# A change to a kernel

A Trainium2 kernel in raw Bass. Each change is traced through the code before it is run; then its result is given, and at the end why.

## The inputs

From the reference program:

~~~python
D_MODEL = 1024
BATCH = 1
SEQ = 512
DEPTH = 1
HEAD_DIM = 64
FOX_HEADS = 8
SB_HEADS = 8
FOX_WIDTH = FOX_HEADS * HEAD_DIM
SB_WIDTH = SB_HEADS * HEAD_DIM
MIX_WIDTH = FOX_WIDTH + SB_WIDTH
IN_COLS = 3 * FOX_WIDTH + FOX_HEADS + 3 * SB_WIDTH
Q_BLOCK = 128
FORGET_BIAS_INIT = 3.0
N_EXPERTS = 32
TOP_K = 4
D_FF = D_MODEL
SWIGLU_LIMIT = 7.0
SWIGLU_ALPHA = 1.702
EXPERT_BLOCK = 128
NORM_EPS = 1e-5
kernel_name = "hybrid_fox_stickbreak_moe_layer"
_drawn_inputs = setup_inputs
def setup_inputs(seed: int = 0) -> dict:
    key = jax.random.key(seed)
    ks = jax.random.split(key, 16)
    f32 = jnp.float32
    nrm = lambda k, shp, s: jax.random.normal(k, shp, f32) * s
    return {
        "x": nrm(ks[0], (BATCH, SEQ, D_MODEL), 1.0),
        "attn_norm_g": 1.0 + nrm(ks[1], (D_MODEL,), 0.02),
        "w_in": nrm(ks[2], (D_MODEL, IN_COLS), D_MODEL ** -0.5),
        "b_forget": FORGET_BIAS_INIT + nrm(ks[3], (FOX_HEADS,), 0.1),
        "fox_out_g": 1.0 + nrm(ks[4], (FOX_WIDTH,), 0.02),
        "sb_out_g": 1.0 + nrm(ks[5], (SB_WIDTH,), 0.02),
        "w_out": nrm(ks[6], (MIX_WIDTH, D_MODEL), MIX_WIDTH ** -0.5),
        "ffn_norm_g": 1.0 + nrm(ks[7], (D_MODEL,), 0.02),
        "w_router": nrm(ks[8], (D_MODEL, N_EXPERTS), D_MODEL ** -0.5),
        "b_router": nrm(ks[9], (N_EXPERTS,), 0.01),
        "w_gate_up": nrm(ks[10], (N_EXPERTS, D_MODEL, 2 * D_FF), D_MODEL ** -0.5),
        "b_gate_up": nrm(ks[11], (N_EXPERTS, 2 * D_FF), 0.01),
        "w_down": nrm(ks[12], (N_EXPERTS, D_FF, D_MODEL), D_FF ** -0.5),
        "b_down": nrm(ks[13], (N_EXPERTS, D_MODEL), 0.01),
        "final_norm_g": 1.0 + nrm(ks[14], (D_MODEL,), 0.02),
    }
def setup_inputs(seed=0):
    import zlib
    import numpy as np
    out = dict(_drawn_inputs(seed))
    spreads = {}
    factors = {'b_gate_up': 8.0, 'b_down': 8.0, 'final_norm_g': 2.881}
    for name, (base, spread) in spreads.items():
        noise = np.random.default_rng([zlib.crc32(name.encode()), seed]).standard_normal(out[name].shape)
        drawn = base * np.exp(spread * noise) if base else spread * noise
        out[name] = __import__('jax').numpy.asarray(drawn.astype(out[name].dtype))
    for name, factor in factors.items():
        out[name] = (out[name] * factor).astype(out[name].dtype)
    return out
~~~

## The kernel

This version passes the check below. Parts that the changes do not touch are left out, as marked.

~~~python
from contextlib import ExitStack
import concourse.bass as bass
from concourse import mybir
P = 128
D = 1024
SEQ = 512
NT = SEQ // P
KD = D // P
HEADS = 8
DH = 64
GW = HEADS * DH
NE = 32
TOPK = 4
FF = 1024
BLK = 104
FEW = 64
# ... lines 17 to 19 left out
SCALE = 1.0 / DH ** 0.5
# ... lines 21 to 32 left out
AX = mybir.AxisListType
# ... lines 34 to 37 left out
def hybrid_layer(nc, x, attn_norm_g, w_in, b_forget, fox_out_g, sb_out_g, w_out, ffn_norm_g,
                 w_router, b_router, w_gate_up, b_gate_up, w_down, b_down, final_norm_g, out):
    ctx = ExitStack()
    with ctx:
        def sb(name, shape, dt=F32):
            return ctx.enter_context(nc.sbuf_tensor(name, shape, dt))
        def sem(name):
            return ctx.enter_context(nc.semaphore(name))
        h2_rows = nc.dram_tensor("h2_rows", [SEQ + P, D], F32, kind="Internal").ap()
# ... lines 47 to 49 left out
        xres = sb("xres", [P, NT, D])
# ... lines 51 to 65 left out
        bd_tmp = part(rows_buf[:], NT, D)
        gu_rows = part(rows_buf[:, 0:1024], 2, 512)
        colsT = part(cols_buf[:], KD, SEQ)
        h2 = part(cols_buf[:], NT, D)
# ... lines 70 to 77 left out
        onehot = part(big[:, 4096:4608], NT, TOPK, NE)
        onehot_g = part(big[:, 4608:5120], NT, TOPK, NE)
        gT = big[0:NE, 5120:5632]
        bdown_sb = big[0:NE, 5632:6656]
# ... lines 82 to 91 left out
        logits = part(big[:, 11264:11392], NT, NE)
        maskf = part(big[:, 11392:11520], NT, NE)
        w_r = part(big[:, 11520:11776], KD, NE)
        sel = part(big[:, 2048:2048 + NT * BLK], NT, BLK)
        ident = sb("ident", [P, P])
# ... lines 97 to 99 left out
        before = sb("before", [P, P], BF16)
# ... lines 101 to 106 left out
        br_b = sb("br_b", [P, NE])
        bgu = sb("bgu", [P, NE, 16])
        ssq = sb("ssq", [P, 16])
        rstd = sb("rstd", [P, 16])
        msq = sb("msq", [P, 16])
        sq = sb("sq", [P, 2, SEQ])
        sqsum = sb("sqsum", [P, SEQ])
        zf = xg_f[:, 0, :]
        lf = xg_f[:, 1, :]
        negc_sb = xg_f[:, 2, :]
        nmax = sb("nmax", [P, 32])
        rsum = sb("rsum", [P, 32])
# ... lines 119 to 125 stand in the diff
        maskb = sb("maskb", [P, NT, NE], BF16)
        gate_et = sb("gate_et", [P, NE * NT])
        rank_et = sb("rank_et", [P, NE * NT])
        counts = sb("counts", [P, NE])
        extra = sb("extra", [P, NE])
        onesrow = sb("onesrow", [P, NE])
        onescol = sb("onescol", [P, 2])
        cumx = sb("cumx", [P, NE])
        iota = sb("iota", [P, P])
# ... lines 135 to 147 left out
        padsel = sb("padsel", [BLK, 1])
        idx_next = sb("idx_next", [BLK, 1], I32)
        idx_now = sb("idx_now", [BLK, 1], I32)
        gate_next = sb("gate_next", [BLK, 1])
# ... lines 152 to 157 stand in the diff
        f_in = sem("f_in")
        bgu_in = sem("bgu_in")
        r_in = sem("r_in")
        bdown_in = sem("bdown_in")
# ... lines 162 to 165 left out
        h2_out = sem("h2_out")
# ... lines 167 to 199 left out
        bd_copied = sem("bd_copied")
        op_done = sem("op_done")
        x1_ready = sem("x1_ready")
        ss1 = sem("ss1")
        h2_ready = sem("h2_ready")
        h2t_done = sem("h2t_done")
        h2t_read = sem("h2t_read")
        rt_done = sem("rt_done")
        gl_ready = sem("gl_ready")
        mask_ready = sem("mask_ready")
        rank_done = sem("rank_done")
        gate_ready = sem("gate_ready")
        gt_done = sem("gt_done")
        gt_read = sem("gt_read")
        bd_done = sem("bd_done")
        acc_ready = sem("acc_ready")
# ... lines 216 to 237 left out
        rt_read = sem("rt_read")
        msq_ready = sem("msq_ready")
        root_ready = sem("root_ready")
        y0_ready = sem("y0_ready")
# ... lines 242 to 247 left out
        OFF_F = 3 * GW
        OFF_B = OFF_F + HEADS
        mix_cols = [OFF_B, OFF_B + GW, OFF_B + 2 * GW, 0, GW, 2 * GW]
        def mix_source(n):
            if n < 6:
                return w_in[:, mix_cols[n]:mix_cols[n] + GW].rearrange("(k p) c -> p k c", p=P)
            r = GW if n == 6 else 0
            return w_out[r:r + GW, :].rearrange("(k p) c -> p k c", p=P)
        def mix_tile(n):
            return part(ring[:, n % MIX_SLOTS, :], *((KD, 512) if n < 6 else (4, D)))
        def gu_tile(q):
            return part(ring[:, q, :], KD, 512)
        def down_tile(h):
# ... lines 261 to 266 stand in the diff
        def prob_tile(u):
            return wk[:, 4 + u % 2, :] if u < 32 else wk[:, u % 4, :]
        block = ctx.enter_context(nc.Block())
        @block.sync
        def _(sp):
            xv = x[0].rearrange("(t p) d -> p t d", p=P)
            for t in range(NT):
                sp.dma_start(xres[:, t, :], xv[:, t, :]).then_inc(x_in[t], 16)
# ... lines 275 to 315 left out
        def _(pool):
            chain = [0]
            def link(ins):
                chain[0] += 1
                ins.then_inc(pstep, 1)
                pool.wait_ge(pstep, chain[0])
            def tri(dst, keep, fill, op, step, mult, width=P):
                link(nc.gpsimd.memset(dst, keep))
                return nc.gpsimd.affine_select(out=dst, in_=dst, compare_op=op, fill=fill, base=0,
                                               pattern=[[step, width]], channel_multiplier=mult)
            tri(ident[:], 0.0, 1.0, ALU.not_equal, -1, 1).then_inc(consts, 1)
            nc.gpsimd.memset(zrow, 0.0).then_inc(zero_ok, 1)
            nc.gpsimd.memset(onescol[:], 1.0).then_inc(consts, 1)
# ... lines 329 to 335 left out
            nc.gpsimd.iota(iota[:], [[1, P]], base=0, channel_multiplier=0,
                           allow_small_or_imprecise_dtypes=True).then_inc(consts, 1)
            nc.gpsimd.iota(padrow[:], [[1, 1]], base=SEQ, channel_multiplier=1,
                           allow_small_or_imprecise_dtypes=True).then_inc(consts, 1)
            nc.gpsimd.iota(info[:, :, 0], [[P, NT]], base=0, channel_multiplier=1,
                           allow_small_or_imprecise_dtypes=True).then_inc(consts, 1)
            nc.gpsimd.iota(item_f[:], [[1, NI]], base=0, channel_multiplier=0,
# ... lines 343 to 349 left out
            for c in range(NPAIR):
# ... lines 351 to 353 left out
                if c % 4 == 0:
                    ins = nc.gpsimd.tensor_copy(sqsum[:], sq[:, c % 2, :])
                else:
                    ins = nc.gpsimd.tensor_tensor(sqsum[:], sqsum[:], sq[:, c % 2, :], ALU.add)
                ins.then_inc(sq_summed, 1)
                pool.wait_ge(sq_summed, c + 1)
            def pause(c):
                nc.gpsimd.tensor_tensor(pausing[:, c:c + 1], onesrow[0:1, 0:1], onesrow[0:1, 0:1], ALU.add
                                        ).then_inc(paused, 1)
            def gather():
# ... lines 364 to 378 stand in the diff
            with pool.Fori(0, n_items) as i:
                pool.wait_ge(paused, i * 2 + 1)
                pool.wait_ge(idx_ready, i + 2)
# ... lines 382 to 384 left out
                pool.wait_ge(y0_ready, i + (NT + 1))
# ... lines 386 to 388 left out
                pool.indirect_dma_start(out=acc_rows, out_offset=bass.IndirectOffsetOnAxis(ap=idx_now[:, 0:1], axis=0),
                                        in_=ysb, in_offset=None, compute_op=ALU.add).then_inc(scattered, 16)
            pool.wait_ge(scattered, n_items * 16 + 16)
        @block.scalar
        def _(act):
            chain = [0]
            def link(ins):
                chain[0] += 1
                ins.then_inc(astep, 1)
                act.wait_ge(astep, chain[0])
            root_count = [0]
            def root(col, n):
                c = slice(col, col + n)
                root_count[0] += 1
                act.wait_ge(msq_ready, root_count[0])
                link(nc.scalar.activation(msq[:, c], msq[:, c], ACT.Ln))
                nc.scalar.activation(rstd[:, c], msq[:, c], ACT.Exp, scale=0.5).then_inc(root_ready, 1)
# ... lines 406 to 415 left out
            act.dma_start(br_b[:], b_router.rearrange("(a h) -> a h", a=1).to_broadcast([P, NE])).then_inc(r_in, 16)
            act.wait_ge(zero_ok, 1)
            act.dma_start(h2_rows[SEQ:SEQ + P, :], zrow).then_inc(pads_out, 16)
            for t in range(NT):
                act.wait_ge(x_in[t], 16)
                nc.scalar.activation(rows[:, t, :], xres[:, t, :], ACT.Square, accum_out=ssq[:, t:t + 1]).then_inc(ssx, 1)
                root(t, 1)
# ... lines 423 to 438 left out
            def read_proj(n):
# ... lines 440 to 442 left out
                if g in (2, 5):
                    dst = v_sb[:, c, (GW if g == 2 else 0):(GW if g == 2 else 0) + GW]
                    ins = nc.scalar.copy(dst, ps[:, :])
                else:
                    slot = {0: 0, 1: 4, 3: 8, 4: 12}[g] + c
                    if g in (0, 3):
                        ins = nc.scalar.activation(qk[:, slot, :], ps[:, :], ACT.Copy, scale=SCALE)
                    else:
                        ins = nc.scalar.copy(qk[:, slot, :], ps[:, :])
                ins.then_inc(proj_read, 1)
# ... lines 453 to 464 left out
            def prob(u):
# ... lines 466 to 469 left out
                if g == 0:
                    nc.scalar.activation(p, p, ACT.Exp).then_inc(prob_ready, 1)
                else:
                    c = u - 32
                    nc.scalar.activation(p, p, ACT.Exp, scale=-1.0,
                                         bias=nmax[:, c:c + 1], accum_out=rsum[:, c:c + 1]).then_inc(prob_ready, 1)
            def copy_probT(u):
# ... lines 477 to 480 left out
                nc.scalar.copy(wk[:, 6 + u % 2, 0:w], pt_bank[u % 2][:, 0:w]).then_inc(probT_a, 1)
            def square(c):
# ... lines 483 to 485 left out
                nc.scalar.activation(sq[:, c % 2, :], pv_bank[c % 2][:, :], ACT.Square).then_inc(sq_ready, 1)
# ... lines 487 to 489 left out
            for n in range(NU // 2 + 3):
# ... lines 491 to 507 left out
                if n == 22:
                    root(4, 4)
            root(8, 4)
# ... lines 511 to 531 stand in the diff
            act.wait_ge(items_ready, 1)
            n_items = act.value_load(n_items_sb[0:1, 0:1], min_val=NE, max_val=NE + EXTRA_MAX)
            with act.Fori(0, n_items) as i:
                few = act.value_load(item_few[0:1, bass.ds(i, 1)], min_val=0, max_val=1)
# ... lines 536 to 539 left out
                with act.If(few):
                    for p in range(2):
                        act.wait_ge(rows_done, before_i * 2 + (p + 1))
                        nc.scalar.copy(gu_rows[:, p, :], pt_bank[p][:, :]).then_inc(rows_read, 1)
# ... lines 544 to 551 left out
                nc.scalar.activation(ysb[:, 0:512], pv_bank[0][0:BLK, :], ACT.Copy, scale=gate_now[:, 0:1]
                                     ).then_inc(y0_ready, 1)
            nc.scalar.preload_act_table_set("natural_log_exp_and_others")
            act.dma_start(fing, final_norm_g.rearrange("(a d) -> a d", a=1).to_broadcast([P, D])).then_inc(fing_in, 16)
            act.wait_ge(scattered, n_items * 16 + 16)
            for t in range(NT):
                act.dma_start(xres[:, t, :], acc_rows[t * P:(t + 1) * P, :]).then_inc(x_in[t], 16)
            for t in range(NT):
                act.wait_ge(x_in[t], 32)
                nc.scalar.activation(rows[:, t, :], xres[:, t, :], ACT.Square, accum_out=ssq[:, t:t + 1]).then_inc(ssf, 1)
                root(t, 1)
# ... lines 563 to 567 left out
        def _(dve):
            chain = [0]
            def link(ins):
                chain[0] += 1
                ins.then_inc(dstep, 1)
                dve.wait_ge(dstep, chain[0])
            rms_count = [0]
            def rms(col, n, width, src=None):
                c = slice(col, col + n)
                nc.vector.tensor_scalar(msq[:, c], ssq[:, c] if src is None else src, 1.0 / width, EPS, ALU.mult, ALU.add).then_inc(msq_ready, 1)
                rms_count[0] += 1
                dve.wait_ge(root_ready, rms_count[0])
                link(nc.vector.reciprocal(rstd[:, c], rstd[:, c]))
# ... lines 581 to 590 left out
            def read_bgu():
                dve.wait_ge(bgu_done, 1)
                nc.vector.tensor_copy(bgu[:].rearrange("p e c -> p c e"),
                                      pt_bank[0][:, :].rearrange("p (c e) -> p c e", e=NE)).then_inc(bgu_read, 1)
# ... lines 595 to 599 left out
            def forget_sum():
                dve.wait_ge(lf_abs, 1)
                link(nc.vector.scalar_tensor_tensor(out=lf, in0=zf, scalar=0.0, in1=lf, op0=ALU.max, op1=ALU.add))
                dve.wait_ge(consts, 13)
                nc.vector.tensor_tensor_scan(out=negc_sb, data0=onesrow[0:HEADS, 0:1].to_broadcast([HEADS, SEQ]),
                                             data1=lf, initial=0.0, op0=ALU.mult, op1=ALU.add).then_inc(negc_ready, 1)
            def arg(u):
                g, h, t = tile_of(u)
                w = (t + 1) * P
                if g == 0:
                    dve.wait_ge(softln, u + 1)
                    z = sc_bank[u % 2][:, 0:w]
                    link(nc.vector.scalar_tensor_tensor(out=wk[:, 2, 0:w], in0=z, scalar=0.0, in1=wk[:, u % 2, 0:w],
                                                        op0=ALU.max, op1=ALU.add))
                    link(nc.vector.tensor_tensor_scan(out=wk[:, 3, w - 1::-1], data0=onesrow[:, 0:1].to_broadcast([P, w]),
                                                      data1=wk[:, 2, w - 1::-1], initial=0.0,
                                                      op0=ALU.mult, op1=ALU.add))
                    if u >= 2:
                        dve.wait_ge(probT_done, u - 1)
                    nc.vector.tensor_tensor(wk[:, 4 + u % 2, 0:w], z, wk[:, 3, 0:w], ALU.subtract).then_inc(arg_ready, 1)
                else:
# ... lines 621 to 626 left out
                    nc.vector.tensor_tensor_reduce(out=prob_tile(u)[:, 0:w], in0=sc_bank[u % 2][:, 0:w],
                                                   in1=negc[:, h, 0:w], scale=-1.0, scalar=3e38, op0=ALU.add,
                                                   op1=ALU.min, accum_out=nmax[:, c:c + 1]).then_inc(arg_ready, 1)
            def copy_probT(u):
# ... lines 631 to 635 left out
                nc.vector.tensor_copy(wk[:, 6 + u % 2, 0:w], pt_bank[u % 2][:, 0:w]).then_inc(probT_v, 1)
            def scale_prob(u):
# ... lines 638 to 640 left out
                link(nc.vector.reciprocal(rinv[:, c:c + 1], rsum[:, c:c + 1]))
                nc.vector.tensor_scalar(prob_tile(u)[:, 0:w], prob_tile(u)[:, 0:w], rinv[:, c:c + 1], None, ALU.mult
                                        ).then_inc(scaled, 1)
            def read_y(c):
                dve.wait_ge(sq_ready, c + 1)
                k = (4 if c < 4 else 0) + c % 4
                nc.vector.tensor_scalar(yT[:, k, :], pv_bank[c % 2][:, :], g_mix[:, k:k + 1], None, ALU.mult
# ... lines 648 to 654 stand in the diff
                c = slice(half * 512, half * 512 + 512)
# ... lines 656 to 662 stand in the diff
                    read_bgu()
                    forget_z()
                for u in (2 * n - 2, 2 * n - 1):
                    if 32 <= u < NU:
# ... lines 667 to 672 left out
                for u in (2 * n - 2, 2 * n - 1):
                    if 0 <= u < 32:
                        copy_probT(u)
                if n >= 6 and (n - 6) % 4 == 0:
# ... lines 677 to 684 stand in the diff
                rms(12 + t, 1, D)
                nc.vector.tensor_scalar(h2[:, t, :], xres[:, t, :], rstd[:, 12 + t:13 + t], None, ALU.mult
                                        ).then_inc(h2_ready, 1)
            def read_h2t(t):
                for hf in range(2):
                    dve.wait_ge(h2t_done, 2 * t + hf + 1)
                    nc.vector.tensor_tensor(h2T[:, 4 * hf:4 * hf + 4, t * P:(t + 1) * P],
# ... lines 692 to 735 stand in the diff
                in1=pj_bank[0][:, 0:NT * NE].rearrange("p (t e) -> p t e", e=NE), op0=ALU.mult, op1=ALU.add))
            link(nc.vector.tensor_copy(counts[:], pj_bank[0][:, NT * NE:(NT + 1) * NE]))
            link(nc.vector.tensor_scalar(rel[:], rank_et[:, 0:NT], item_b[:, 0:1], None, ALU.subtract))
            nc.vector.tensor_copy(info[:, :, 2], gate_et[:, 0:NT]).then_inc(gu_used, 2)
            for t in range(NT):
                ins = nc.vector.tensor_scalar(sel[:, t, :], iota[:, 0:BLK], rel[:, t:t + 1], None, ALU.is_equal)
            ins.then_inc(sel_ready, 1)
            def read_idx():
                ps = pj_bank[0]
                nc.vector.tensor_copy(gate_next[:], ps[0:BLK, 2:3])
                link(nc.vector.tensor_scalar(padsel[:], ps[0:BLK, 1:2], 0.0, padrow[0:BLK, 0:1], ALU.is_equal, ALU.mult))
                nc.vector.tensor_tensor(idx_next[:], padsel[:], ps[0:BLK, 0:1], ALU.add).then_inc(idx_ready, 1)
            def read_xt():
                for hf in range(2):
                    ins = nc.vector.tensor_tensor(
                        xgT[:, 4 * hf:4 * hf + 4, :], pt_bank[hf][:, 0:4 * BLK].rearrange("p (k c) -> p k c", c=BLK),
                        g_ffn[:, 4 * hf:4 * hf + 4].rearrange("p (k a) -> p k a", a=1).to_broadcast([P, 4, BLK]),
                        ALU.mult)
# ... lines 754 to 761 stand in the diff
                                              op0=ALU.mult, op1=ALU.add))
            nc.vector.tensor_copy(few_before[:, 1:NE], few_sum[:, 0:NE - 1])
            link(nc.vector.tensor_scalar(extra[:], counts[:], float(BLK), None, ALU.is_gt))
            for b in range(2, MAXBLK):
                link(nc.vector.scalar_tensor_tensor(out=extra[:], in0=counts[:], scalar=float(b * BLK), in1=extra[:],
                                                    op0=ALU.is_gt, op1=ALU.add))
            link(nc.vector.tensor_tensor_scan(out=cumx[:], data0=onesrow[:], data1=extra[:], initial=0.0,
                                              op0=ALU.mult, op1=ALU.add))
            link(nc.vector.tensor_scalar(n_items_sb[:], cumx[0:1, NE - 1:NE], float(NE), None, ALU.add))
            cum_b = cumx[:].rearrange("p (a e) -> p a e", a=1).to_broadcast([P, NX, NE])
            ext_b = extra[:].rearrange("p (a e) -> p a e", a=1).to_broadcast([P, NX, NE])
            j_b = iota[:, 0:NX].rearrange("p (j a) -> p j a", a=1).to_broadcast([P, NX, NE])
            link(nc.vector.tensor_tensor(itemcmp, cum_b, j_b, ALU.is_le))
            link(nc.vector.tensor_tensor(itemcmp2, itemcmp, ext_b, ALU.mult))
            link(nc.vector.tensor_reduce(item_f[:, NE:NI], itemcmp, AX.X, ALU.add))
            link(nc.vector.tensor_scalar(item_f[:, NE:NI], item_f[:, NE:NI], float(NE - 1), None, ALU.min))
            link(nc.vector.tensor_reduce(cxj[:], itemcmp2, AX.X, ALU.add))
            link(nc.vector.tensor_tensor(cxj[:], iota[:, 0:NX], cxj[:], ALU.subtract))
            link(nc.vector.tensor_scalar(item_b[:, NE:NI], cxj[:], float(BLK), float(BLK) - FAR, ALU.mult, ALU.add))
# ... lines 781 to 787 left out
            with dve.Fori(0, n_items) as i:
# ... lines 789 to 793 left out
                nc.vector.tensor_scalar(rel[:], rank_et[:, bass.ds(e_next * NT, NT)], item_b[:, bass.ds(i + 1, 1)],
                                        None, ALU.subtract).then_inc(rel_ready, 1)
                nc.vector.tensor_copy(info[:, :, 2], gate_et[:, bass.ds(e_next * NT, NT)])
                dve.wait_ge(rel_ready, i + 1)
                for t in range(NT):
                    ins = nc.vector.tensor_scalar(sel[:, t, :], iota[:, 0:BLK], rel[:, t:t + 1], None, ALU.is_equal)
                ins.then_inc(sel_ready, 1)
                dve.wait_ge(bias_ready, i + 1)
                for q in range(4):
                    gt, ut, st, ps = gtile[q % 2], utile[q % 2], stile[q % 2], sc_bank[q % 2]
                    dve.wait_ge(gu_done, i * 4 + (q + 1))
                    for jj in range(2):
                        c = 4 * q + 2 * jj
                        gi = nc.vector.tensor_scalar(gt[:, jj, :], ps[:, (2 * jj) * BLK:(2 * jj + 1) * BLK],
                                                     biasc[:, c:c + 1], LIMIT, ALU.add, ALU.min)
# ... lines 809 to 815 left out
                    nc.vector.tensor_scalar(ut, ut, -LIMIT, 1.0, ALU.max, ALU.add).then_inc(u_step, 1)
                    dve.wait_ge(u_step, i * 8 + (2 * q + 1))
                    dve.wait_ge(g_ready, i * 4 + (q + 1))
                    nc.vector.tensor_tensor(ut, gt, ut, ALU.mult).then_inc(u_step, 1)
                    dve.wait_ge(u_step, i * 8 + (2 * q + 2))
                    dve.wait_ge(s_ready, i * 4 + (q + 1))
                    nc.vector.tensor_tensor(actT[:, 2 * q:2 * q + 2, :], ut, st, ALU.mult).then_inc(act_ready, 1)
                    if q == 0:
# ... lines 824 to 830 left out
                        nc.vector.tensor_scalar(padsel[:], ps0[0:BLK, 1:2], 0.0, padrow[0:BLK, 0:1], ALU.is_equal,
                                                ALU.mult).then_inc(pad_step, 1)
                        dve.wait_ge(pad_step, i + 1)
                        nc.vector.tensor_tensor(idx_next[:], padsel[:], ps0[0:BLK, 0:1], ALU.add).then_inc(idx_ready, 1)
# ... lines 835 to 838 left out
                with dve.If(few):
                    nc.vector.tensor_scalar(ysb[0:FEW, 512:D], pv_bank[1][FEW:2 * FEW, :], gate_now[0:FEW, 0:1], None,
                                            ALU.mult).then_inc(y1_ready, 1)
# ... lines 842 to 844 left out
            for t in range(NT):
# ... lines 846 to 848 left out
                nc.vector.scalar_tensor_tensor(out=rows[:, t, :], in0=xres[:, t, :], scalar=rstd[:, t:t + 1], in1=fing,
                                               op0=ALU.mult, op1=ALU.mult).then_inc(fin_ready, 1)
        @block.tensor
        def _(pe):
            pe.wait_ge(consts, 1)
            pe.wait_ge(xn_ready, NT)
            for k in range(KD):
                if k >= 2:
                    pe.wait_ge(tr_used_a if k % 2 == 0 else tr_used_v, k // 2)
                for t in range(NT):
                    last = nc.tensor.transpose(pj_bank[k % 2][:, t * P:(t + 1) * P], rows[:, t, k * P:(k + 1) * P],
                                               ident[:])
                last.then_inc(tr_done, 1)
            pe.wait_ge(tr_used_a, KD // 2)
            pe.wait_ge(tr_used_v, KD // 2)
            def transpose_bgu():
                pe.wait_ge(bgu_in, 16)
                for c in range(16):
                    q, r = c // 2, c % 2
                    last = nc.tensor.transpose(pt_bank[0][:, c * NE:(c + 1) * NE],
                                               bgu_rows[:, q * 256 + r:q * 256 + r + 255:2], ident[0:NE, 0:NE])
                last.then_inc(bgu_done, 1)
            def forget_logits():
                pe.wait_ge(f_in, 32)
                for k in range(KD):
                    last = nc.tensor.matmul(pt_bank[1][0:HEADS, :], w_f[:, k, :], colsT[:, k, :],
                                            start=(k == 0), stop=(k == KD - 1))
                last.then_inc(f_done, 1)
            def project(n):
# ... lines 878 to 884 left out
                for k in range(KD):
                    if g in (2, 5):
                        last = nc.tensor.matmul(ps[:, :], colsT[:, k, c * P:(c + 1) * P], w[:, k, :],
                                                start=(k == 0), stop=(k == KD - 1))
                    else:
                        last = nc.tensor.matmul(ps[:, :], w[:, k, c * P:(c + 1) * P], colsT[:, k, :],
                                                start=(k == 0), stop=(k == KD - 1))
                last.then_inc(proj_done, 1)
            def scores(n):
# ... lines 894 to 901 left out
                for lo, hi in ((0, t * P), (t * P, (t + 1) * P)):
                    if lo == hi:
                        continue
                    for j in (0, 1):
                        h = tile_of(2 * n + j)[1]
                        c, r = (0 if g == 0 else 8) + h // 2, slice(j * DH, (j + 1) * DH)
                        nc.tensor.matmul(sc_bank[j][:, lo:hi], qk[r, c, t * P:(t + 1) * P], qk[r, c + 4, lo:hi],
                                         start=True, stop=(lo < t * P))
                for j in (0, 1):
                    nc.tensor.matmul(sc_bank[j][:, t * P:(t + 1) * P], identb[:],
                                     (mask_strict if g == 0 else mask_causal)[:], start=False, stop=True
                                     ).then_inc(score_done, 1)
            def transpose_prob(u):
# ... lines 915 to 924 left out
                for s in range(t + 1):
                    last = nc.tensor.transpose(pt_bank[u % 2][:, s * P:(s + 1) * P],
                                               prob_tile(u)[:, s * P:(s + 1) * P], ident[:])
                last.then_inc(probT_done, 1)
            def attend(n):
# ... lines 930 to 938 left out
                for s in range(t + 1):
                    for j in (0, 1):
                        o = (GW if g == 0 else 0) + tile_of(2 * n + j)[1] * DH
                        last = nc.tensor.matmul(pv_bank[c % 2][j * DH:(j + 1) * DH, t * P:(t + 1) * P],
                                                v_sb[:, s, o:o + DH], wk[:, 6 + j, s * P:(s + 1) * P],
                                                start=(s == 0), stop=(s == t))
# ... lines 945 to 954 stand in the diff
                g, t, half = m // 8, (m % 8) // 2, m % 2
                if m % 8 == 0:
# ... lines 957 to 963 stand in the diff
                for k in range(4):
                    last = nc.tensor.matmul(pj_bank[m % 2][:, :], yT[:, (4 if g == 0 else 0) + k, t * P:(t + 1) * P],
                                            w[:, k, half * 512:half * 512 + 512], start=(k == 0), stop=(k == 3))
                last.then_inc(op_done, 1)
# ... lines 968 to 971 left out
            for n in range(NU // 2 + 3):
# ... lines 973 to 978 left out
                for u in (2 * n - 2, 2 * n - 1):
                    if 0 <= u < NU:
                        if u == 0:
                            pe.wait_ge(bgu_read, 1)
                            pe.wait_ge(zf_ready, 1)
# ... lines 984 to 992 stand in the diff
                    if t >= 1:
                        pe.wait_ge(h2t_read, 2 * t - 1 + hf)
                    for k in range(4):
                        kk = 4 * hf + k
                        last = nc.tensor.transpose(pt_bank[hf][:, k * P:(k + 1) * P], xres[:, t, kk * P:(kk + 1) * P],
                                                   ident[:])
                    last.then_inc(h2t_done, 1)
            def router(t):
                pe.wait_ge(h2t_read, 2 * t + 2)
                pe.wait_ge(r_in, 32)
                if t >= 2:
                    pe.wait_ge(rt_read, t - 1)
                for k in range(KD):
                    last = nc.tensor.matmul(sc_bank[t % 2][:, 0:NE], h2T[:, k, t * P:(t + 1) * P], w_r[:, k, :],
                                            start=(k == 0), stop=(k == KD - 1))
                last.then_inc(rt_done, 1)
# ... lines 1009 to 1014 stand in the diff
                    router(t - 2)
# ... lines 1016 to 1021 stand in the diff
                top = min(t, NT - 1)
                for s in range(top + 1):
# ... lines 1024 to 1036 stand in the diff
                                            start=(t == 0), stop=(t == NT - 1))
                last.then_inc(idx_done, 1)
            def transpose_x():
                for k in range(KD):
                    hf, kk = k // 4, k % 4
                    last = nc.tensor.transpose(pt_bank[hf][:, kk * BLK:(kk + 1) * BLK], xg[:, k * P:(k + 1) * P],
                                               ident[0:BLK, 0:BLK])
# ... lines 1044 to 1058 stand in the diff
            pe.wait_ge(items_ready, 1)
            n_items = pe.value_load(n_items_sb[0:1, 0:1], min_val=NE, max_val=NE + EXTRA_MAX)
            with pe.Fori(0, n_items) as i:
                pe.wait_ge(xt_ready, i + 1)
# ... lines 1063 to 1067 left out
                def gate_up(q):
# ... lines 1069 to 1071 left out
                    for jj in range(2):
                        for r in range(2):
                            o = (2 * jj + r) * BLK
                            for k in range(KD):
                                last = nc.tensor.matmul(sc_bank[q % 2][:, o:o + BLK],
                                                        w[:, k, jj * 256 + r:jj * 256 + r + 255:2], xgT[:, k, :],
                                                        start=(k == 0), stop=(k == KD - 1))
                    last.then_inc(gu_done, 1)
                def gate_up_rows(p, ks):
                    for k in ks:
                        for h in range(2):
                            if k == 0:
                                pe.wait_ge(landed[2 * p + h], i * 16 + 48)
                            last = nc.tensor.matmul(pt_bank[p][h * FEW:(h + 1) * FEW, :], xgT[:, k, 0:FEW],
                                                    gu_tile(2 * p + h)[:, k, :], start=(k == 0), stop=(k == KD - 1))
                    if ks[-1] == KD - 1:
                        last.then_inc(rows_done, 1)
# ... lines 1089 to 1091 left out
                def turn_rows(p):
                    for h in range(2):
                        for jj in range(2):
                            for r in range(2):
                                o = (2 * jj + r) * BLK
                                hs = slice(h * FEW, (h + 1) * FEW)
                                last = nc.tensor.transpose(sc_bank[h][:, o:o + FEW],
                                                           gu_rows[hs, p, jj * 256 + r:jj * 256 + r + 255:2],
                                                           ident[hs, hs])
                        last.then_inc(gu_done, 1)
                def down(rows, first, ks):
                    for k in ks:
# ... lines 1104 to 1107 left out
                        if k == 0:
                            pe.wait_ge(y0_ready, i + NT)
# ... lines 1110 to 1114 left out
                        for half in range(2):
                            last = nc.tensor.matmul(pv_bank[half][first[half]:first[half] + rows, :], actT[:, k, 0:rows],
                                                    w[:, k % 4, half * 512:half * 512 + 512],
                                                    start=(k == 0), stop=(k == KD - 1))
                        if k == 3:
                            last.then_inc(half_done, 1)
                    if ks[-1] == KD - 1:
                        last.then_inc(down_done, 1)
# ... lines 1123 to 1158 left out
~~~

## The check

Each version is built for the chip and then run in the instruction-level simulator with its race detector on. The run must end, and the outputs must be finite and agree with the reference within bounds. A version can fail by a data race, a semaphore race, a deadlock, NaN or inf, wrong values, a read of memory that it has not written, or a refusal by the build. The simulator fills memory that was never written with NaN and refuses most reads of bytes that still belong to an earlier tile.

## Change 1, to the kernel above

~~~diff
--- before.py
+++ after.py
@@ -119,7 +119,7 @@
         rinv = sb("rinv", [P, 32])
         top8 = sb("top8", [P, NT, 8])
         topi = sb("topi", [P, NT, 8], U32)
-        topf = sb("topf", [P, NT, 8])
+        topk_places = sb("topk_places", [P, NT * TOPK])
         gexp = sb("gexp", [P, NT, TOPK])
         gsum = sb("gsum", [P, NT])
         ginv = sb("ginv", [P, NT])
@@ -152,6 +152,8 @@
         gate_now = sb("gate_now", [BLK, 1])
         bank = [ctx.enter_context(nc.psum_tensor(f"bank{i}", [P, 512], F32)) for i in range(8)]
         sc_bank, pt_bank, pv_bank, pj_bank = bank[0:2], bank[2:4], bank[4:6], bank[6:8]
+        ssq_bank = [pj_bank[0], sc_bank[0]]
+        bd_bank = pv_bank + pt_bank + pv_bank + sc_bank
         landed = [sem(f"landed{s}") for s in range(SLOTS)]
         x_in = [sem(f"x_in{t}") for t in range(NT)]
         g_in = sem("g_in")
@@ -261,6 +263,7 @@
             return part(ring[:, 4 + h, :], 4, D)
         NU = 2 * HEADS * NT
         NPAIR = HEADS
+        OUT_B_STEPS = [23, 24, 25, 27, 29, 31, 33, 34]
         def tile_of(u):
             r = u % 32
             return u // 32, 2 * (r // 8) + r % 2, (r % 8) // 2
@@ -364,15 +367,19 @@
                 pool.indirect_dma_start(out=xg, out_offset=None, in_=h2_rows,
                                         in_offset=bass.IndirectOffsetOnAxis(ap=idx_next[:, 0:1], axis=0)
                                         ).then_inc(gathered, 16)
+            def add_bd(m):
+                t, half = m // 2, m % 2
+                pool.wait_ge(bd_copied, m + 1)
+                c = slice(half * 512, half * 512 + 512)
+                nc.gpsimd.tensor_tensor(xres[:, t, c], xres[:, t, c], bd_tmp[:, t, c], ALU.add).then_inc(acc_ready, 1)
+            add_bd(0)
+            add_bd(1)
             pool.wait_ge(h2_out, 16 * NT)
             pool.wait_ge(pads_out, 16)
             pool.wait_ge(idx_ready, 1)
             gather()
-            for m in range(2 * NT):
-                t, half = m // 2, m % 2
-                pool.wait_ge(bd_copied, m + 1)
-                c = slice(half * 512, half * 512 + 512)
-                nc.gpsimd.tensor_tensor(xres[:, t, c], xres[:, t, c], bd_tmp[:, t, c], ALU.add).then_inc(acc_ready, 1)
+            for m in range(2, 2 * NT):
+                add_bd(m)
             pool.wait_ge(acc_out, 16 * NT)
             pool.wait_ge(items_ready, 1)
             n_items = pool.value_load(n_items_sb[0:1, 0:1], min_val=NE, max_val=NE + EXTRA_MAX)
@@ -511,21 +518,36 @@
             act.wait_ge(y_ready, NPAIR)
             act.dma_start(w_r, w_router.rearrange("(k p) c -> p k c", p=P)).then_inc(r_in, 16)
             act.dma_start(bdown_sb, b_down).then_inc(bdown_in, 16)
-            for t in range(NT + 2):
-                if t < NT:
-                    act.wait_ge(x1_ready, 2 * NT + 2 * (t + 1))
-                    nc.scalar.activation(h2[:, t, :], xres[:, t, :], ACT.Square,
-                                         accum_out=ssq[:, 12 + t:13 + t]).then_inc(ss1, 1)
-                    root(12 + t, 1)
-                    act.wait_ge(h2_ready, t + 1)
-                    act.dma_start(h2_rows[t * P:(t + 1) * P, :], h2[:, t, :]).then_inc(h2_out, 16)
-                if t >= 2:
-                    act.wait_ge(gl_ready, t - 1)
-                    nc.scalar.activation(gexp[:, t - 2, :], gexp[:, t - 2, :], ACT.Exp).then_inc(y0_ready, 1)
-            for m in range(2 * NT):
-                t, half = m // 2, m % 2
-                act.wait_ge(bd_done, m + 1)
-                nc.scalar.copy(bd_tmp[:, t, half * 512:half * 512 + 512], sc_bank[m % 2][:, :]).then_inc(bd_copied, 1)
+            for t in range(NT):
+                act.wait_ge(x1_ready, 2 * NT + 2 * (t + 1))
+                nc.scalar.activation(h2[:, t, :], xres[:, t, :], ACT.Square,
+                                     accum_out=ssq[:, 12 + t:13 + t]).then_inc(ss1, 1)
+                root(12 + t, 1)
+                act.wait_ge(h2_ready, t + 1)
+                act.dma_start(h2_rows[t * P:(t + 1) * P, :], h2[:, t, :]).then_inc(h2_out, 16)
+            def gate_exp(t):
+                act.wait_ge(gl_ready, t + 1)
+                nc.scalar.activation(gexp[:, t, :], gexp[:, t, :], ACT.Exp).then_inc(y0_ready, 1)
+            def copy_gates(t):
+                act.wait_ge(gt_done, t + 1)
+                nc.scalar.copy(gT[:, t * P:(t + 1) * P], pj_bank[1][0:NE, t * P:(t + 1) * P]).then_inc(gt_read, 1)
+            def copy_bd(t):
+                for half in (0, 1):
+                    act.wait_ge(bd_done, 2 * t + half + 1)
+                    nc.scalar.copy(bd_tmp[:, t, half * 512:half * 512 + 512], bd_bank[2 * t + half][:, :]
+                                   ).then_inc(bd_copied, 1)
+            gate_exp(0)
+            gate_exp(1)
+            copy_gates(0)
+            copy_gates(1)
+            copy_bd(0)
+            gate_exp(2)
+            gate_exp(3)
+            copy_bd(1)
+            copy_gates(2)
+            copy_gates(3)
+            copy_bd(2)
+            copy_bd(3)
             for t in range(NT):
                 act.wait_ge(acc_ready, 2 * (t + 1))
                 act.dma_start(acc_rows[t * P:(t + 1) * P, :], xres[:, t, :]).then_inc(acc_out, 16)
@@ -648,7 +670,7 @@
                                         ).then_inc(y_ready, 1)
             def norm_y(g):
                 dve.wait_ge(ssy_done, g + 1)
-                rms(4 + 4 * g, 4, GW, pt_ssq)
+                rms(4 + 4 * g, 4, GW, ssq_bank[g][:, 0:8].rearrange("p (t a) -> p t a", a=2)[:, :, 0])
             def read_op(m):
                 g, t, half = m // 8, (m % 8) // 2, m % 2
                 dve.wait_ge(op_done, m + 1)
@@ -656,7 +678,6 @@
                 nc.vector.scalar_tensor_tensor(out=xres[:, t, c], in0=pj_bank[m % 2][:, :],
                                                scalar=rstd[:, 4 + 4 * g + t:5 + 4 * g + t], in1=xres[:, t, c],
                                                op0=ALU.mult, op1=ALU.add).then_inc(x1_ready, 1)
-            pt_ssq = pj_bank[0][:, 0:8].rearrange("p (t a) -> p t a", a=2)[:, :, 0]
             dve.wait_ge(tr_done, KD)
             for n in range(NU // 2 + 3):
                 if n == 0:
@@ -677,8 +698,9 @@
                     read_y((n - 6) // 4)
                 if n == 22:
                     norm_y(0)
-                if 24 <= n < 32:
-                    read_op(n - 24)
+                if n - 1 in OUT_B_STEPS:
+                    read_op(OUT_B_STEPS.index(n - 1))
+            read_op(7)
             norm_y(1)
             def norm_1(t):
                 dve.wait_ge(ss1, t + 1)
@@ -692,44 +714,62 @@
                                             pt_bank[hf][:, :].rearrange("p (k c) -> p k c", c=P),
                                             g_ffn[:, 4 * hf:4 * hf + 4].rearrange("p (k a) -> p k a", a=1)
                                             .to_broadcast([P, 4, P]), ALU.mult).then_inc(h2t_read, 1)
-            def route(t):
+            def route(ts):
+                a, b = ts[0], ts[-1] + 1
+                n = b - a
                 dve.wait_ge(r_in, 32)
-                dve.wait_ge(rt_done, t + 1)
-                nc.vector.scalar_tensor_tensor(out=logits[:, t, :], in0=sc_bank[t % 2][:, 0:NE],
-                                               scalar=rstd[:, 12 + t:13 + t], in1=br_b[:], op0=ALU.mult, op1=ALU.add
-                                               ).then_inc(rt_read, 1)
-                dve.wait_ge(rt_read, t + 1)
-                link(nc.vector.max(top8[:, t, :], logits[:, t, :]))
-                nc.vector.tensor_scalar(gexp[:, t, :], top8[:, t, 0:TOPK], top8[:, t, 0:1], None, ALU.subtract
-                                        ).then_inc(gl_ready, 1)
-                link(nc.vector.max_index(topi[:, t, :], top8[:, t, :], logits[:, t, :]))
-                link(nc.vector.tensor_copy(topf[:, t, :], topi[:, t, :]))
+                for t in ts:
+                    dve.wait_ge(rt_done, t + 1)
+                    nc.vector.scalar_tensor_tensor(out=logits[:, t, :], in0=sc_bank[t % 2][:, 0:NE],
+                                                   scalar=rstd[:, 12 + t:13 + t], in1=br_b[:], op0=ALU.mult, op1=ALU.add
+                                                   ).then_inc(rt_read, 1)
+                for t in ts:
+                    dve.wait_ge(rt_read, t + 1)
+                    ins = nc.vector.max(top8[:, t, :], logits[:, t, :])
+                link(ins)
+                for t in ts:
+                    ins = nc.vector.max_index(topi[:, t, :], top8[:, t, :], logits[:, t, :])
+                link(ins)
+                for t in ts:
+                    nc.vector.tensor_scalar(gexp[:, t, :], top8[:, t, 0:TOPK], top8[:, t, 0:1], None, ALU.subtract
+                                            ).then_inc(gl_ready, 1)
+                link(nc.vector.tensor_copy(topk_places[:, a * TOPK:b * TOPK].rearrange("p (t k) -> p t k", k=TOPK),
+                                           topi[:, a:b, 0:TOPK]))
+                oh = onehot[:, a:b].rearrange("p t k e -> p (t k) e")
                 link(nc.vector.tensor_tensor(
-                    onehot[:, t], iota[:, 0:NE].rearrange("p (b e) -> p b e", b=1).to_broadcast([P, TOPK, NE]),
-                    topf[:, t, 0:TOPK].rearrange("p (k a) -> p k a", a=1).to_broadcast([P, TOPK, NE]), ALU.is_equal))
-                link(nc.vector.tensor_reduce(maskf[:, t, :], onehot[:, t].rearrange("p k e -> p e k"), AX.X, ALU.add))
-                nc.vector.tensor_copy(maskb[:, t, :], maskf[:, t, :]).then_inc(mask_ready, 1)
-            def gate(t):
-                dve.wait_ge(y0_ready, t + 1)
-                link(nc.vector.tensor_reduce(gsum[:, t:t + 1], gexp[:, t, :], AX.X, ALU.add))
-                link(nc.vector.reciprocal(ginv[:, t:t + 1], gsum[:, t:t + 1]))
-                link(nc.vector.tensor_scalar(gexp[:, t, :], gexp[:, t, :], ginv[:, t:t + 1], None, ALU.mult))
-                link(nc.vector.tensor_tensor(onehot_g[:, t], onehot[:, t],
-                                             gexp[:, t, :].rearrange("p (k a) -> p k a", a=1)
-                                             .to_broadcast([P, TOPK, NE]), ALU.mult))
-                nc.vector.tensor_reduce(gate_et[:].rearrange("p (e t) -> p t e", t=NT)[:, t, :],
-                                        onehot_g[:, t].rearrange("p k e -> p e k"), AX.X, ALU.add).then_inc(gate_ready, 1)
-            for t in range(NT + 2):
-                if t < NT:
-                    read_op(8 + 2 * t)
-                    read_op(9 + 2 * t)
-                if 1 <= t <= NT:
+                    oh, iota[:, 0:NE].rearrange("p (b e) -> p b e", b=1).to_broadcast([P, n * TOPK, NE]),
+                    topk_places[:, a * TOPK:b * TOPK].rearrange("p (k a) -> p k a", a=1).to_broadcast([P, n * TOPK, NE]),
+                    ALU.is_equal))
+                link(nc.vector.tensor_reduce(maskf[:, a:b, :], onehot[:, a:b].rearrange("p t k e -> p t e k"), AX.X,
+                                             ALU.add))
+                nc.vector.tensor_copy(maskb[:, a:b, :], maskf[:, a:b, :]).then_inc(mask_ready, n)
+            def gate(ts):
+                a, b = ts[0], ts[-1] + 1
+                n = b - a
+                dve.wait_ge(y0_ready, b)
+                link(nc.vector.tensor_reduce(gsum[:, a:b], gexp[:, a:b, :], AX.X, ALU.add))
+                link(nc.vector.reciprocal(ginv[:, a:b], gsum[:, a:b]))
+                link(nc.vector.tensor_tensor(gexp[:, a:b, :], gexp[:, a:b, :],
+                                             ginv[:, a:b].rearrange("p (t a) -> p t a", a=1).to_broadcast([P, n, TOPK]),
+                                             ALU.mult))
+                link(nc.vector.tensor_tensor(onehot_g[:, a:b].rearrange("p t k e -> p (t k) e"),
+                                             onehot[:, a:b].rearrange("p t k e -> p (t k) e"),
+                                             gexp[:, a:b, :].rearrange("p t (k a) -> p (t k) a", a=1)
+                                             .to_broadcast([P, n * TOPK, NE]), ALU.mult))
+                nc.vector.tensor_reduce(gate_et[:].rearrange("p (e t) -> p t e", t=NT)[:, a:b, :],
+                                        onehot_g[:, a:b].rearrange("p t k e -> p t e k"), AX.X, ALU.add
+                                        ).then_inc(gate_ready, n)
+            for t in range(NT):
+                read_op(8 + 2 * t)
+                read_op(9 + 2 * t)
+                if t >= 1:
                     read_h2t(t - 1)
-                if t < NT:
-                    norm_1(t)
-                if t >= 2:
-                    route(t - 2)
-                    gate(t - 2)
+                norm_1(t)
+            route((0, 1))
+            read_h2t(NT - 1)
+            gate((0, 1))
+            route((2, 3))
+            gate((2, 3))
             dve.wait_ge(rank_done, 1)
             link(nc.vector.scalar_tensor_tensor(
                 out=rank_et[:].rearrange("p (e t) -> p t e", t=NT), in0=maskf, scalar=-FAR,
@@ -754,8 +794,6 @@
                 ins.then_inc(xt_ready, 1)
             dve.wait_ge(idx_done, 1)
             read_idx()
-            dve.wait_ge(gt_done, 1)
-            nc.vector.tensor_copy(gT, pt_bank[0][0:NE, :]).then_inc(gt_read, 1)
             nc.vector.tensor_scalar(item_few[:, 0:NE], counts[0:1, :], float(FEW), None, ALU.is_le)
             link(nc.vector.tensor_scalar(few_sum[:], counts[0:1, :], float(FEW), None, ALU.is_le))
             link(nc.vector.tensor_tensor_scan(out=few_sum[:], data0=onesrow[0:1, :], data1=few_sum[:], initial=0.0,
@@ -945,10 +983,8 @@
                 last.then_inc(pv_done, 1)
             def sum_squares(g):
                 pe.wait_ge(sq_summed, 4 * (g + 1))
-                if g == 1:
-                    pe.wait_ge(x1_ready, 8)
                 for t in range(NT):
-                    last = nc.tensor.matmul(pj_bank[0][:, 2 * t:2 * t + 2], sqsum[:, t * P:(t + 1) * P], onescol[:],
+                    last = nc.tensor.matmul(ssq_bank[g][:, 2 * t:2 * t + 2], sqsum[:, t * P:(t + 1) * P], onescol[:],
                                             start=True, stop=True)
                 last.then_inc(ssy_done, 1)
             def project_out(m):
@@ -957,7 +993,8 @@
                     n = 6 + g
                     pe.wait_ge(landed[n % MIX_SLOTS], 16 * (n // MIX_SLOTS + 1))
                     pe.wait_ge(y_ready, 4 * (g + 1))
-                    pe.wait_ge(msq_ready, 5 + g)
+                    if g == 0:
+                        pe.wait_ge(msq_ready, 5)
                 if m >= 2:
                     pe.wait_ge(x1_ready, m - 1)
                 w = mix_tile(6 + g)
@@ -984,9 +1021,8 @@
                         transpose_prob(u)
                 if n == 21:
                     sum_squares(0)
-                if 23 <= n < 31:
-                    project_out(n - 23)
-            sum_squares(1)
+                if n in OUT_B_STEPS:
+                    project_out(OUT_B_STEPS.index(n))
             def transpose_h2(t):
                 pe.wait_ge(x1_ready, 8 + 2 * (t + 1))
                 for hf in range(2):
@@ -1009,6 +1045,8 @@
             for t in range(NT):
                 project_out(8 + 2 * t)
                 project_out(9 + 2 * t)
+                if t == 0:
+                    sum_squares(1)
                 if t > 0:
                     transpose_h2(t - 1)
                 if t > 1:
@@ -1016,6 +1054,27 @@
             transpose_h2(NT - 1)
             router(NT - 2)
             router(NT - 1)
+            def transpose_gates(t):
+                pe.wait_ge(gate_ready, t + 1)
+                if t == 0:
+                    pe.wait_ge(x1_ready, 4 * NT)
+                gv = gate_et[:].rearrange("p (e t) -> p t e", t=NT)
+                nc.tensor.transpose(pj_bank[1][0:NE, t * P:(t + 1) * P], gv[:, t, :], ident[:]).then_inc(gt_done, 1)
+            def gated_bias(t):
+                pe.wait_ge(gt_read, t + 1)
+                pe.wait_ge(bdown_in, 16)
+                for half in (0, 1):
+                    m = 2 * t + half
+                    if m == 2:
+                        pe.wait_ge(h2t_read, 2 * NT)
+                    if m in (4, 5):
+                        pe.wait_ge(bd_copied, m - 3)
+                    nc.tensor.matmul(bd_bank[m][:, :], gT[:, t * P:(t + 1) * P], bdown_sb[:, half * 512:half * 512 + 512],
+                                     start=True, stop=True).then_inc(bd_done, 1)
+            for t in (0, 1):
+                transpose_gates(t)
+            for t in (0, 1):
+                gated_bias(t)
             pe.wait_ge(mask_ready, NT)
             pe.wait_ge(x1_ready, 4 * NT)
             for t in range(NT + 1):
@@ -1024,13 +1083,6 @@
                     last = nc.tensor.matmul(pj_bank[0][:, t * NE:(t + 1) * NE], (before if s == t else ones)[:],
                                             maskb[:, s, :], start=(s == 0), stop=(s == top))
             last.then_inc(rank_done, 1)
-            def transpose_gates():
-                pe.wait_ge(gate_ready, NT)
-                pe.wait_ge(h2t_read, 2 * NT)
-                gv = gate_et[:].rearrange("p (e t) -> p t e", t=NT)
-                for t in range(NT):
-                    last = nc.tensor.transpose(pt_bank[0][0:NE, t * P:(t + 1) * P], gv[:, t, :], ident[:])
-                last.then_inc(gt_done, 1)
             def slot_rows():
                 for t in range(NT):
                     last = nc.tensor.matmul(pj_bank[0][0:BLK, 0:4], sel[:, t, :], info[:, t, :],
@@ -1044,15 +1096,11 @@
                 last.then_inc(xt_done, 1)
             pe.wait_ge(sel_ready, 1)
             slot_rows()
-            transpose_gates()
-            pe.wait_ge(gt_read, 1)
-            pe.wait_ge(bdown_in, 16)
-            for m in range(2 * NT):
-                t, half = m // 2, m % 2
-                if m >= 2:
-                    pe.wait_ge(bd_copied, m - 1)
-                nc.tensor.matmul(sc_bank[m % 2][:, :], gT[:, t * P:(t + 1) * P], bdown_sb[:, half * 512:half * 512 + 512],
-                                 start=True, stop=True).then_inc(bd_done, 1)
+            for t in (2, 3):
+                transpose_gates(t)
+            for t in (2, 3):
+                gated_bias(t)
+            pe.wait_ge(bd_copied, 4)
             pe.wait_ge(gathered, 16)
             transpose_x()
             pe.wait_ge(bd_copied, 2 * NT)
~~~

### Trace

1. The diff in order.
   - `topf` [P,NT,8] becomes `topk_places` [P,16].
   - New bank lists are `ssq_bank = [pj_bank[0], sc_bank[0]]` and `bd_bank = pv, pt, pv, sc`.
   - `OUT_B_STEPS` respaces output projections 0–7.
   - Pool: `add_bd(0)` and `add_bd(1)` move before the first `gather()`.
   - ACT: exps, gate copies (formerly DVE) and bias copies become one sequence after the h2 loop.
   - DVE: `norm_y` reads `ssq_bank[g]`, `read_op` follows the new steps, and `route` and `gate` work on pairs of t.
   - DVE's wait on `gt_done` and its copy to `gT` go.
   - PE: `sum_squares(1)` moves after `project_out(9)`, and its `x1_ready` wait goes. The `msq_ready` wait stays only for g=0.
   - PE: `transpose_gates(t)` now targets `pj_bank[1]`, one increment per t. `gated_bias(t)` targets `bd_bank`. Both run in two halves around the rank and slot matmuls.

2. `topk_places`. `link(nc.vector.tensor_copy(topk_places[:, a*TOPK:b*TOPK]...` writes columns 0–7, then 8–15. Its source `topi[:, a:b, 0:TOPK]` follows a linked `max_index`, which follows a linked `max`. The next operand reads exactly those columns, after the link. Storage shrinks. Closed.

3. `OUT_B_STEPS`. PE issues m=0..7 at n=23,24,25,27,29,31,33,34. DVE reads m=0..6 at n=24,25,26,28,30,32,34, then `read_op(7)`. Could a wait lead its producer? At n=25, m=2 needs `x1_ready` 1, from DVE step 24. At n=27, m=3 needs 2, from step 25. At n=34, m=7 needs 6, from `read_op(5)` at step 32. Each producer step is earlier, so the bank alternation holds.

4. `sum_squares(1)` and the waits removed with it. It writes `sc_bank[0][:, 0:8]`. Might DVE still be reading scores there? `project_out(9)` precedes it on PE and waits `x1_ready` 8, which `read_op(7)` gives after every `arg`. `norm_y(1)` waits `ssy_done` 2. The next writer of that bank, `router(0)`, waits `h2t_read` 2, and `read_h2t(0)` follows `norm_y(1)` on DVE. Dropping `msq_ready` for g=1 is safe, because `pj_bank[0]` no longer holds those sums and m=8 waits `x1_ready` 7. There is no cycle: `project_out(8)` and `(9)` need only reads 6 and 7, both before `norm_y(1)`.

5. Router pairing. `route((0,1))` needs `rt_done` 2. `router(1)` needs `h2t_read` 4, from `read_h2t(1)` in DVE trip 2. `router(2)` needs `rt_read` 1 and `h2t_read` 6; `router(3)` needs `rt_read` 2 and `h2t_read` 8, given by `read_h2t(3)` straight after the first `route`. `transpose_h2(3)` needs at most `h2t_read` 6. All can be met.

6. Gate shapes and counts. For pair (0,1), `oh` is [P,8,32], the mask reduction takes [P,2,32,4] to [P,2,32], and `gate_et` is written through a [P,2,32] view. The dependent operations are linked. `mask_ready` and `gate_ready` rise by 2 twice, reaching 4; `gl_ready` reaches 4 singly. `y0_ready` still gets four exps, so the later `i + NT` bases stand. Incrementing a compute semaphore by 2 already occurs with `gu_used`.

7. `transpose_gates(0)`, first use of `pj_bank[1]`. Is `project_out(15)` still being read? `pe.wait_ge(x1_ready, 4 * NT)` waits for 16, after `read_op(15)`. Closed for that reader.

8. `transpose_gates(1)` against `copy_gates(0)`. PE runs `for t in (0, 1): transpose_gates(t)`. The second call waits only `gate_ready` 2, but the pair's final reduction adds 2 at once, so that wait was met when the first call ran. It then writes `pj_bank[1][0:32, 128:256]`.
   ACT, having finished `gate_exp(1)`, stands at `act.wait_ge(gt_done, 1)` and then reads `pj_bank[1][0:32, 0:128]`. The first transpose gives that count. Does anything hold ACT until transpose 1 ends? The wait is `t + 1` = 1, not 2. Does anything hold transpose 1 until ACT has read? The first `gt_read` wait is in `gated_bias(0)`, after both transposes. Neither side is held.

9. Do disjoint columns excuse it? Bank 7 holds 2 KiB per partition, and all four 128-column fp32 regions lie in it, on partitions 0–31. The Trainium skill's PSUM page states that a TensorE write and a ScalarE read in one bank and one 32-partition quadrant collide even at disjoint columns, with an error and mostly wrong reads. It says to guard by bank and quadrant. The addresses therefore do not close it. The version before had one `gt_done` after all four transposes, so its copy followed every write.

10. The second half repeats it. `transpose_gates(2)` and `(3)` need `gate_ready` 3 and 4, both long met. `copy_gates(2)` waits `gt_done` 3 while transpose 3 may run. If ACT is late, in `copy_bd(1)`, the overlap may vanish in time, but no semaphore makes it so.

11. `bd_bank`. m=0,1 use `pv_bank`, whose readers precede `x1_ready` 16. m=2,3 use `pt_bank` after `h2t_read` 8. m=4,5 return to `pv_bank` after `bd_copied` 1 and 2. m=6,7 use `sc_bank` after `gate_ready` 4, which follows the router reads. `transpose_x` into `pt_bank` follows `bd_copied` 4. Here each half has its own bank, so the ACT copy of one and the PE write of the next differ in bank.

12. Liveness. `add_bd(0)` and `(1)` need `bd_copied` 2, from `copy_bd(0)`, which needs only `gt_read` 2 and PE work before the rank. `gate_exp(2)` needs `route((2,3))`, which needs routers already issued. `copy_gates(2)` needs `slot_rows`, then `sel_ready`, then `gate((2,3))`, then `y0_ready` 4, all earlier on ACT. No cycle appears. Other users of the `bd_tmp` buffer stand partly in left-out lines.

13. Weighing. Banks, counts and waits close everywhere except `pj_bank[1]` in the gate transposes. There a TensorE write and a ScalarE read of one bank and quadrant are unordered, and the first pair is issued back to back just as ACT is released. The forecast is a PSUM bank conflict reported as a race. The doubt is whether the detector counts disjoint columns of one bank; by bytes alone the version would look ordered.

Verdict before the run: it fails with a data race (chance of passing: 27 in 100).

### Result

The version failed with a data race.

~~~text
PsumBankConflict: PSUM bank conflict (core 0): Activation READ(bank7) and the earlier PE WRITE(bank7) both use PSUM bank 7, partitions 0-31, and nothing orders them: the earlier instruction is PE instruction #882 and engine Activation is only synchronized with PE instructions through #881.
Prior Instruction I-3306 :  PE Matmult wait:S[gate_ready]>=2 out=[dt.float32@bank7_set+128:[[512, 32], [1, 128]]] in=[dt.float32@ident_set:[[128, 128], [1, 128]], dt.float32@gate_et_set+1:[[128, 128], [4, 32]]] start_tensor_calc=True stop_tensor_calc=True is_transpose=True tile_size=(128, 32) tile_position=(0, 0)  update:S[gt_done]++1
Current Instruction I-912 : ACT TensorCopy wait:S[gt_done]>=1 out=[dt.float32@big_set+5120:[[12288, 32], [1, 128]]] in=[dt.float32@bank7_set:[[512, 32], [1, 128]]]  update:S[gt_read]++1
~~~

## Trying a fix

Steps 8 and 9 of the trace found this fault. I-3306 is `transpose_gates(1)`, writing bank7 at +128 as PE #882; I-912 is `copy_gates(0)`, released by `gt_done`>=1 and so ordered only through #881. Step 10's second pair needs the same cure.

~~~diff
--- before.py
+++ after.py
@@ -530,5 +530,5 @@
                 nc.scalar.activation(gexp[:, t, :], gexp[:, t, :], ACT.Exp).then_inc(y0_ready, 1)
             def copy_gates(t):
-                act.wait_ge(gt_done, t + 1)
+                act.wait_ge(gt_done, 2 * (t // 2) + 2)
                 nc.scalar.copy(gT[:, t * P:(t + 1) * P], pj_bank[1][0:NE, t * P:(t + 1) * P]).then_inc(gt_read, 1)
             def copy_bd(t):
~~~

The copies now wait for `gt_done` 2, 2, 4 and 4, so each pair is read after both of its transposes. PE cannot start transposes 2 and 3 before `gated_bias(1)` has seen `gt_read` 2. No transpose inside a pair waits for a gate copy, so no cycle arises. The counts and storage stay as they are. The remaining risk is a second fault in the regrouped routing or in reused buffers whose lines are partly left out. Chance of passing: 82 in 100.

The patched version passed the check.

The run confirms that waiting for `gt_done` 2, 2, 4 and 4 satisfies the check; the patched version was not run on a chip. The patch cures the fault and gives up only the overlap of a copy with its pair's second transpose. The forecast's "No transpose inside a pair waits for a gate copy" is too wide: transposes 2 and 3 follow the `gt_read` 2 wait. No transpose waits for a copy of its own pair, and that is enough to exclude a cycle there. The second pair's wait was not tested alone.

## Why change 1 failed

The deciding rule is on the Trainium skill's PSUM page: accesses by two engines to one bank and 32-partition quadrant must be ordered, even at disjoint columns. Before the change, a single `gt_done` after all four transposes kept the copy behind every write.

A chip would be exposed as well: the page records a hardware error and mostly wrong reads when such accesses overlap. Whether they overlap in time here is not run.

The trace in hindsight. The forecast before the first run was right. Step 8 decided it, and step 9 supplied the bank rule.

Step 12 is inexact in "which needs only `gt_read` 2": `gated_bias(0)` waits `gt_read` 1, and also `bdown_in` 16, though `copy_gates(1)`, which gives `gt_read` 2, does stand before `copy_bd(0)` on ACT. Its "all earlier on ACT" holds only for `y0_ready` 4: `slot_rows` runs on PE, and `sel_ready` and `gate((2, 3))` come from DVE. Step 4's "need only reads 6 and 7" likewise leaves out the waits of `project_out(8)` on `landed` and on `y_ready` 8. The findings of no cycle are unaffected.

The doubt in step 13, whether disjoint columns of one bank count, is settled: the check counts by bank and quadrant. The second pair in step 10 has the same gap, which no message names; the patched version waits for 4 there. Steps 4 and 12 rest partly on left-out lines, for the `arg` calls and the other users of `bd_tmp`.

To carry over. When one completion count over several PE writes to a PSUM bank is split into a count for each, check that the reader on another engine still waits for every write already free to run in that bank and quadrant, not only for its own columns, or that such a write is held until the read is done.
